# A change to a kernel

A Trainium2 kernel in raw Bass. Each change is traced through the code before it is run; then its result is given, and at the end why.

## The inputs

From the reference program:

~~~python
D_MODEL = 1024
BATCH = 1
SEQ = 512
DEPTH = 1
CHUNK = 64
N_META = 16
Q_BLOCK = 128
ATT_HEADS = 8
ATT_HEAD_DIM = 64
ATT_WIDTH = ATT_HEADS * ATT_HEAD_DIM
SSM_WIDTH = 512
SSM_GROUP = 16
SSM_GROUPS = SSM_WIDTH // SSM_GROUP
SSM_STATE = 64
N_BRANCHES = 2
IN_COLS = 3 * ATT_WIDTH + ATT_HEADS + SSM_WIDTH + N_BRANCHES * D_MODEL
SPLIT_IDX = [ATT_WIDTH, 2 * ATT_WIDTH, 3 * ATT_WIDTH, 3 * ATT_WIDTH + ATT_HEADS,
             3 * ATT_WIDTH + ATT_HEADS + SSM_WIDTH]
PEER_HEADS = 8
N_KEYS = 128
N_EXPERTS = N_KEYS * N_KEYS
PEER_TOPK = 16
KEY_DIM = 256
HALF_KEY = KEY_DIM // 2
RMS_EPS = 1e-6
NEG_INF = -1e30
kernel_name = "hybrid_fox_s5_peer_block"
~~~

The reference program's inputs, by name, type and shape:

~~~text
x: float32 [1, 512, 1024]
meta_tokens: float32 [16, 1024]
mix_norm_g: float32 [1, 1024]
w_in: float32 [1, 1024, 4104]
b_forget: float32 [1, 8]
b_gate: float32 [1, 2048]
w_att_branch: float32 [1, 512, 1024]
ssm_a_re: float32 [1, 32, 64]
ssm_a_im: float32 [1, 32, 64]
ssm_log_dt: float32 [1, 32]
ssm_b_re: float32 [1, 32, 64, 16]
ssm_b_im: float32 [1, 32, 64, 16]
ssm_c_re: float32 [1, 32, 16, 64]
ssm_c_im: float32 [1, 32, 16, 64]
ssm_d: float32 [1, 32, 16]
w_glu_val: float32 [1, 512, 1024]
w_glu_gate: float32 [1, 512, 1024]
w_out: float32 [1, 1024, 1024]
ffn_norm_g: float32 [1, 1024]
w_query: float32 [1, 1024, 2048]
sub_keys: float32 [1, 8, 2, 128, 128]
expert_u: float32 [1, 16384, 1024]
expert_v: float32 [1, 16384, 1024]
out_norm_g: float32 [1024]
~~~

## The kernel

This version passes the check below. Parts that the changes do not touch are left out, as marked.

~~~python
from contextlib import ExitStack
import math
import concourse.bass as bass
from concourse import mybir
ALU = mybir.AluOpType
ACT = mybir.ActivationFunctionType
AX = mybir.AxisListType
F32 = mybir.dt.float32
BF16 = mybir.dt.bfloat16
U32 = mybir.dt.uint32
F32R = mybir.dt.float32r
P = 128
D = 1024
DC = D // P
META = 16
SEQ = 512
L = META + SEQ
TT = SEQ // P
HEADS = 8
DH = 64
AW = HEADS * DH
AC = AW // P
SW = 512
SC = SW // P
GROUPS = 32
GCH = 16
ST = 64
NT = GROUPS * ST // P
PH = 8
HK = 2 * PH
NKEY = 128
TOPK = 16
HALF = SEQ // 2
EPS = 1e-6
NEG = -1e30
BANK = 512
X0 = BANK - L // 2
KEYS0 = [0 if META + (j + 1) * P <= BANK else X0 for j in range(TT)]
TWO_PI_HI = 6.28125
TWO_PI_LO = 2.0 * math.pi - 6.28125
ROUND = 1.5 * 2.0 ** 23
G_WORDS = P * HALF
SLOT = 1024
SMALL_LOADS = 12
WIDTH = [META + HALF, HALF]
FIRST = [0, META + HALF]
SKIP = [META, 0]
W0 = META + HALF
TILES = [(0, 1), (2, 3)]
TPH = TT // 2
O_COS, O_SIN = 0, NT * W0
O_WOUT = 0
O_TOPK = 0
O_KT = 2 * NT * W0
O_QT = [O_KT + AC * L, O_KT + AC * L + AC * HALF]
O_VX = O_QT[1] + AC * HALF
O_VM = O_VX + TT * AW
O_ATT = O_VM + AW
O_Z = O_ATT + AC * HALF
O_UT = [O_Z + SC * HALF, O_Z + SC * HALF + SC * W0]
O_P = O_UT[1] + SC * HALF
O_PT = O_P + 2 * L
O_SMALL = O_PT + 2 * 5 * P
O_CARRY = O_SMALL + 34 * NT
O_GATES = O_CARRY + 8 * NT
O_MERGED = O_GATES + 2 * DC * HALF
O_KEYS = O_MERGED + DC * HALF
O_NCUM = O_KEYS + HK * NKEY
O_PTMP = O_NCUM + L
O_GG = O_PTMP + 2 * HALF
assert O_GG + 3 * HALF <= G_WORDS
TEMP = 4 * D + 96
T_LOOP = 6 * W0 + 2 * HALF
RING = 8
NW1 = 6
SCORES = 4
CAND = TOPK + 7 * 8 + 8
SLOTS = 6
PICKS = PH * TOPK
ROWS = 4 * PICKS
ROWS_PER_STEP, ROWS_PER_MERGE, ROWS_BEFORE_QUERY = 3, 1, 16
FIRST_ROW_STEP = 1
LOOP_ROWS = (NT - FIRST_ROW_STEP) * ROWS_PER_STEP
EARLY = LOOP_ROWS + DC * ROWS_PER_MERGE + ROWS_BEFORE_QUERY
LATE = ROWS - EARLY
AHEAD = 9
def rows_by(n):
    return EARLY + min(LATE, (n + 1) * LATE // (P - 2))
def step_of(rows):
    return next(n for n in range(P) if rows_by(n) >= rows)
def hybrid_program(nc, x, meta, g_mix, g_ffn, g_ffn_row, g_out, w_u, w_k, w_q, w_v, w_f, w_g, b_f, b_g, w_att, w_val,
# ... lines 92 to 141 left out
    place, held, turns = {}, [0] * 4, 0
    before, bank_of, last = {}, {}, [[0, 0] for p in range(4)]
# ... lines 144 to 151 left out
        place[name] = (p, held[p])
        held[p] += 1
        before[name], bank_of[name] = max(last[p][b] for b in banks), banks[0]
        for b in banks:
            last[p][b] = held[p]
    with ExitStack() as ctx:
        sb = lambda name, shape, dt=F32: ctx.enter_context(nc.sbuf_tensor(name, shape, dt))
        sem = lambda name: ctx.enter_context(nc.semaphore(name))
        gate_all = sb("gate_all", [P, G_WORDS])
        chosen = sb("chosen", [P, 3, SEQ])
        cd = sb("cd", [P, 2, NT, 32])
        iota = sb("iota", [P, P])
        zerob = sb("zerob", [P, P], BF16)
        gmix = sb("gmix", [P, DC])
        gffn = sb("gffn", [P, DC])
        bgate = sb("bgate", [P, 2 * DC])
        dsk = sb("dsk", [P, SC])
        bfg = sb("bfg", [HEADS, 1])
        wf = sb("wf", [P, DC, HEADS])
        st = sb("st", [P, 64])
        hnT = sb("hnT", [P, DC, L])
        ring = sb("ring", [P, RING, SLOT])
        temp = sb("temp", [P, TEMP])
        ident = sb("ident", [P, P])
        identb = sb("identb", [P, P], BF16)
        maskb = sb("maskb", [P, P], BF16)
        one_head = sb("one_head", [P, HEADS], BF16)
        q_head = sb("q_head", [P, 2, P])
        y_odd = sb("y_odd", [P, HALF])
        gathered = ring[:, 0:SLOTS, :]
        xrow, fin = ring[:, SLOTS, :], ring[:, SLOTS + 1, :]
        u_in = temp[:, 0:2 * D].rearrange("p (s n) -> p s n", s=2)
        v_in = temp[:, 2 * D:4 * D].rearrange("p (s n) -> p s n", s=2)
        act = [hnT[:, b, 0:HALF] for b in range(2)]
        marks = [hnT[:, 4 + b, 0:HALF].bitcast(BF16).rearrange("p (e t) -> p e t", t=4) for b in range(2)]
        numbers = hnT[:, 6, 0:HALF].bitcast(BF16).rearrange("p (e t) -> p e t", t=4)
        gate_sel = hnT[:, 7, 0:HALF]
        spare = [cd[:].rearrange("p a b c -> p (a b c)")[:, b * HALF:(b + 1) * HALF] for b in range(4)]
        spare += [hnT[:, 2 + b, 0:HALF] for b in range(2)] + [chosen[:, 2, HALF:SEQ]]
        weighed = [spare[n] if n < len(spare) else act[n % 2] for n in range(P)]
        idx = chosen[:, 0, 0:HALF].bitcast(U32)
        wsel = chosen[:, 0, HALF:SEQ]
        first_key = chosen[:, 1, 0:HALF]
        second_key = chosen[:, 1, HALF:HALF + HALF // 2].bitcast(BF16)
        gate_chosen = chosen[:, 2, 0:HALF]
        oh1 = v_in.rearrange("p s (b t e) -> p (s b) t e", b=2, t=4)
        oh2 = [u_in[:, s, b * 512:(b + 1) * 512].rearrange("p (t e) -> p t e", t=4) for s in range(2) for b in range(2)]
        x_dram = nc.dram_tensor("x_dram", [P, D], F32, kind="Internal").ap()
        h1_dram = nc.dram_tensor("h1_dram", [TT, P, D], F32, kind="Internal").ap()
        lower = [ctx.enter_context(nc.psum_tensor(f"pair{p}", [P, 1024], F32)) for p in range(2)]
        upper = ctx.enter_context(nc.psum_tensor("pair23", [P, 2048], F32))
        pairs = [lower[0][:, :], lower[1][:, :], upper[:, 0:1024], upper[:, 1024:2048]]
        u_out = [upper[:, s * BANK:s * BANK + HALF] for s in range(2)]
        junk = upper[:, 2 * BANK:4 * BANK]
        def shaped(v, shape):
            if len(shape) == 1:
                return v
            if len(shape) == 2:
                return v.rearrange("p (a b) -> p a b", a=shape[0])
            if len(shape) == 3:
                return v.rearrange("p (a b c) -> p a b c", a=shape[0], b=shape[1])
            return v.rearrange("p (a b c d) -> p a b c d", a=shape[0], b=shape[1], c=shape[2])
        def region(off, *shape):
            return shaped(gate_all[:, off:off + math.prod(shape)], shape)
        ecos, esin = region(O_COS, NT, W0), region(O_SIN, NT, W0)
        wout = region(O_WOUT, DC, D)
        kT, qT = region(O_KT, AC, L), [region(O_QT[hf], AC, HALF) for hf in range(2)]
        vx, vm = region(O_VX, TT, AW), region(O_VM, AW)
        attT, zT = region(O_ATT, AC, HALF), region(O_Z, SC, HALF)
        uT = [region(O_UT[hf], SC, WIDTH[hf]) for hf in range(2)]
        prob, probT = region(O_P, 2, L), region(O_PT, 2, 5, P)
        small, carry = region(O_SMALL, 34, NT), region(O_CARRY, 8, NT)
        gates, merged = region(O_GATES, 2 * DC, HALF), region(O_MERGED, DC, HALF)
        keysT = region(O_KEYS, HK, NKEY)
        fgate = region(O_ATT, 2, L)
        ncum = gate_all[0:HEADS, O_ATT + 2 * L:O_ATT + 3 * L]
        ncum_parts = region(O_NCUM, L // 2).bitcast(BF16)
        y_hold = [region(O_NCUM + L // 2, HALF), y_odd[:, :]]
        second_part = fgate[0:HEADS, 0, 0:L // 2].bitcast(BF16)
        ptmp = region(O_PTMP, SLOT)
        gg_sig, val_gated = region(O_GG, 2, HALF), [region(O_GG + 2 * HALF, HALF), region(O_PT, HALF)]
        x_first, x_meta = region(O_GATES, TT, D), region(O_KEYS, D)
        gain = region(O_GATES, D)
        braw, bd = region(O_MERGED, 4, NT, GCH), region(O_MERGED + 4 * NT * GCH, 2, NT, 32)
        bprod = chosen[:, 0, :].rearrange("p (a b c) -> p a b c", a=2, b=NT)
        bT = chosen[:, 1:3, :].rearrange("p a (q s) -> p a q s", q=4)
        G = region(0, P, HALF)
        gout = cd[:].rearrange("p a b c -> p (a b c)")
# ... lines 240 to 248 left out
            def take(name, *shape):
                n = math.prod(shape)
                w[name] = shaped(base[:, at[0]:at[0] + n], shape)
                at[0] += n
# ... lines 253 to 307 left out
        lists_ready, topf_ready, cand_ready = sem("lists_ready"), sem("topf_ready"), sem("cand_ready")
        eighths_ready, split_ready = sem("eighths_ready"), sem("split_ready")
        places_ready, pick_done = sem("places_ready"), sem("pick_done")
        gates_raw, gates_exp = sem("gates_raw"), sem("gates_exp")
        idx_ready, chosen_ready = sem("idx_ready"), sem("chosen_ready")
        numbers_ready = sem("numbers_ready")
        oh2_marked, oh1_ready, oh2_ready, onehot_free, gmat_free = (
            sem("oh2_marked"), sem("oh1_ready"), sem("oh2_ready"), sem("onehot_free"), sem("gmat_free"))
        sel_gelu, row_done = sem("sel_gelu"), sem("row_done")
        row_landed = [sem(f"row_landed{i}") for i in range(SLOTS)]
        u_landed = [sem(f"u_landed{i}") for i in range(2)]
        v_landed = [sem(f"v_landed{i}") for i in range(2)]
        u_product, v_product = sem("u_product"), sem("v_product")
        gelu_done, w_ready = sem("gelu_done"), sem("w_ready")
# ... lines 322 to 325 left out
        def vacant(eng, name):
            if before[name]:
                eng.wait_ge(psum_drained[place[name][0]], before[name])
        def filled(eng, name):
            p, k = place[name]
            eng.wait_ge(psum_filled[p], k + 1)
        def drained(eng, name):
            p, k = place[name]
            eng.wait_ge(psum_drained[p], k + 1)
# ... lines 335 to 337 left out
        def product(name):
            p, k = place[name]
            return psum_filled[p], k + 1
        def branches(hf, kinds):
            weights = {"att": w_att, "gg": w_gg, "val": w_val}
            return [((kind, hf, c), weights[kind][c], product((kind, hf, c))) for c in range(DC) for kind in kinds]
        def projections(kind, w, hf):
            return [((kind, hf, c), w[c], product((kind, hf, c))) for c in range(w.shape[0])]
        def values(hf):
            return [(("wv", hf, s), w_v[:, 2 * s:2 * s + 2, :].rearrange("p k n -> p (k n)"),
                     (wv_read, 3 * hf + s + 1) if s < 3 else product(("v", hf))) for s in range(4)]
# ... lines 349 to 370 left out
        def load_weight(sp, which, n):
            loads, slots, landed = rings[which]
            name, src, _ = loads[n]
            s = n % len(slots)
            if n >= len(slots):
                sp.wait_ge(*loads[n - len(slots)][2])
            sp.dma_start(slots[s][:, 0:src.shape[1]], src).then_inc(landed[s], 16)
# ... lines 378 to 380 left out
        def _(sp):
# ... lines 382 to 396 left out
            def residual_in(i):
                if i < TPH:
                    filled(sp, ("y", 1, NT - 1))
                sp.dma_start(h_tile[i % 2], x[i * P:(i + 1) * P, :]).then_inc(x_landed[i % 2], 16)
            def residual_out(i):
                sp.wait_ge(h1_ready, i + 1)
                sp.dma_start(h1_dram[i], h_tile[i % 2]).then_inc(h1_stored, 16)
# ... lines 404 to 447 left out
            def load_u(n):
                if n >= AHEAD + 2:
                    sp.wait_ge(u_product, n - AHEAD - 1)
                sp.dma_start(u_in[:, n % 2, :], expert_u[n]).then_inc(u_landed[n % 2], 16)
            def load_v(n):
                if n >= 2:
                    sp.wait_ge(v_product, n - 1)
                sp.dma_start(v_in[:, n % 2, :], expert_v[n]).then_inc(v_landed[n % 2], 16)
            sp.wait_ge(onehot_free, 4 + HALF // 4)
            load_v(0)
            load_v(1)
            load_u(AHEAD)
            load_u(AHEAD + 1)
            for n in range(P + 1):
                if AHEAD + 2 <= n < P:
# ... lines 463 to 481 left out
            sp.wait_ge(u_product, P - AHEAD)
            sp.dma_start(u_in[:, 0, :], h1_dram[3]).then_inc(res_landed[3], 16)
            for i, src in ((1, fin), (2, xrow), (3, u_in[:, 0, :])):
                sp.wait_ge(out_ready, i + 1)
# ... lines 486 to 488 left out
        def _(pool):
            steps = [0]
            def chain(ins):
                steps[0] += 1
                ins.then_inc(pool_step, 1)
                pool.wait_ge(pool_step, steps[0])
            chain(pool.memset(ident[:], 0.0))
# ... lines 496 to 609 left out
            def gather_to(limit):
                for g in range(issued[0], min(limit, ROWS)):
                    tile, pick_no, part = g // (2 * PICKS), g % PICKS, (g // PICKS) % 2
                    if g >= SLOTS:
                        pool.wait_ge(row_done, g - SLOTS + 1)
                    at = tile * PICKS + pick_no
                    pool.indirect_dma_start(out=gathered[:, g % SLOTS, :], out_offset=None,
                                            in_=(expert_rows, expert_v_rows)[part],
                                            in_offset=bass.IndirectOffsetOnAxis(ap=idx[:, at:at + 1], axis=0))\
                        .then_inc(row_landed[g % SLOTS], 16)
                issued[0] = max(issued[0], limit)
# ... lines 621 to 629 left out
        def _(pe):
            pe.wait_ge(consts_ready, 1)
            def transposes(name, src, rows):
                vacant(pe, name)
                for c in range(DC):
                    mm = pe.transpose(pair(name)[:, c * P:c * P + rows], src[0:rows, c * P:(c + 1) * P], ident[0:rows, 0:rows])
                mm.then_inc(full_sem(name), 1)
            def project(name, rhs, kc, lo, width):
                vacant(pe, name)
                slot, landed, v = weight_at[name]
                pe.wait_ge(landed, v)
                w = slot.rearrange("p (k m) -> p k m", m=P)
                for c in range(kc):
                    mm = pe.matmul(pair(name)[:, 0:width], w[:, c, :], rhs[:, c, lo:lo + width],
                                   start=(c == 0), stop=(c == kc - 1))
                mm.then_inc(full_sem(name), 1)
            def gate_part(hf, n, part):
                name = ("gate", hf, n)
                slot, landed, v = weight_at[name]
                if part == 0:
                    vacant(pe, name)
                    pe.wait_ge(landed, v)
                w, lo = slot.rearrange("p (k m) -> p k m", m=P), FIRST[hf] + SKIP[hf]
                for c in (2 * part, 2 * part + 1):
                    mm = pe.matmul(pair(name)[:, 0:HALF], w[:, c, :], hnT[:, c, lo:lo + HALF],
                                   start=(c == 0), stop=(c == DC - 1))
                if part == 3:
                    mm.then_inc(full_sem(name), 1)
            def inputs(kind, hf, c):
                lo = SKIP[hf] if kind == "q" else 0
                project((kind, hf, c), hnT, DC, FIRST[hf] + lo, WIDTH[hf] - lo)
# ... lines 661 to 679 left out
            def b_times_u(hf, i):
                drained(pe, ("u", hf, i // 4))
                pe.wait_ge(b_chunk_ready, hf * NT + i + 1)
                for a, kind in enumerate(("bu_re", "bu_im")):
                    name = (kind, hf, i)
                    vacant(pe, name)
                    pe.matmul(pair(name)[:, 0:WIDTH[hf]], b_chunk[:, i % 4, a, :], uT[hf][:, i // 4, :],
                              start=True, stop=True).then_inc(full_sem(name), 1)
            def c_times_x(hf, i):
                name = ("y", hf, i)
                vacant(pe, name)
                y, c = pair(name)[:, 0:HALF], i - i % 4
                pe.wait_ge(state_ready, hf * NT + i + 1)
                four = [cd[:, a, c:c + 4, :].rearrange("p a b -> p (a b)") for a in range(2)]
                pe.matmul(y, four[0], xs[0], start=True, stop=False)
                pe.matmul(y, four[1], xs[1], start=False, stop=True).then_inc(full_sem(name), 1)
            def logits(j, h):
                n, at = META + (j + 1) * P, KEYS0[j]
# ... lines 698 to 703 left out
                S = pair(name)
# ... lines 705 to 710 left out
            def turn_prob(j, h):
                name = ("PT", j, h)
                vacant(pe, name)
                pe.wait_ge(prob_ready, j * HEADS + h + 1)
                pe.transpose(pair(name)[:, (j + 1) * P:(j + 2) * P], prob[:, h % 2, 0:P], ident[:])
                for s in range(j + 1):
                    mm = pe.transpose(pair(name)[:, s * P:(s + 1) * P],
                                      prob[:, h % 2, META + s * P:META + (s + 1) * P], ident[:])
                mm.then_inc(full_sem(name), 1)
            def times_v(j, h):
                o = ("O", j, h)
                vacant(pe, o)
                drained(pe, ("PT", j, h))
                O, both = pair(o)[:, 0:P], slice(h // 2 * P, (h // 2 + 1) * P)
                pe.matmul(O, vm[:, both], probT[:, h % 2, j + 1, :], start=True, stop=False)
                for s in range(j + 1):
                    mm = pe.matmul(O, vx[:, s, both], probT[:, h % 2, s, :], start=False, stop=(s == j))
                mm.then_inc(full_sem(o), 1)
            def mixer(hf):
                for c in range(AC):
                    drained(pe, ("k", hf, c))
                    drained(pe, ("q", hf, c))
                drained(pe, ("v", hf))
                if hf == 0:
                    b_times_u(0, 0)
                for i in range(NT + 1):
                    if i < NT:
                        logits(*heads[hf][i])
                    if i >= 1:
                        gate_part(hf, i - 1, 0)
                        turn_prob(*heads[hf][i - 1])
                        gate_part(hf, i - 1, 1)
                        times_v(*heads[hf][i - 1])
                        gate_part(hf, i - 1, 2)
                        if hf == 0:
                            c_times_x(0, i - 1)
                        gate_part(hf, i - 1, 3)
                    if hf == 0 and i + 1 < NT:
                        b_times_u(0, i + 1)
            def branch(kind, hf, c):
                if kind == "att":
                    project((kind, hf, c), attT, AC, 0, HALF)
                else:
                    project((kind, hf, c), (zT, uT[1])[hf], SC, 0, HALF)
# ... lines 755 to 770 left out
            def branches_last():
                for j, h in heads[1][-HEADS:]:
                    drained(pe, ("O", j, h))
                pe.wait_ge(z_ready, 2 * SC)
                for c in range(DC):
                    branch("att", 1, c)
                    branch("gg", 1, c)
                    branch("val", 1, c)
            def second_norm(i):
                pe.wait_ge(hn_ready, TT + 2 + i)
                transposes(("hn2", i), hn_tile[i % 2], P)
            def queries(hf):
                for i in TILES[hf]:
                    drained(pe, ("hn2", i))
                pe.wait_ge(keys_landed, 16)
                for kind, n in query_steps:
                    if kind == "qry":
                        project(("qry", hf, n), hnT, DC, FIRST[hf], HALF)
                        continue
                    name = ("sc", hf, n)
                    vacant(pe, name)
                    drained(pe, ("qry", hf, n))
                    for i in range(TPH):
                        mm = pe.matmul(pair(name)[:, i * P:(i + 1) * P], query_out[n % 2][:, i * P:(i + 1) * P],
                                       keysT[:, n, :], start=True, stop=True)
                    mm.then_inc(full_sem(name), 1)
# ... lines 797 to 872 left out
                mm.then_inc(full_sem(name), 1)
            for i in TILES[1]:
                second_norm(i)
            queries(1)
            for n in range(AHEAD):
                project(("ahead", n), hnT, DC, FIRST[1], HALF)
            pe.sem_inc(onehot_free, 4)
            pe.wait_ge(chosen_ready, 1)
            for a in range(3):
                name = ("idx", a)
                vacant(pe, name)
                for i in range(TPH):
                    mm = pe.transpose(pair(name)[:, i * P:(i + 1) * P],
# ... lines 886 to 889 left out
            def open_sums():
                for p in range(2):
                    for b in range(8):
                        pe.matmul(pairs[p][:, b * P:(b + 1) * P], zerob[:], zerob[:], start=True, stop=False,
                                  skip_group_check=True)
            def u_part(n):
                pe.wait_ge(u_landed[n % 2], 16 * ((n - AHEAD) // 2 + 1))
                pe.wait_ge(gelu_done, n - 1)
                for c in range(DC):
                    mm = pe.matmul(u_out[n % 2], u_in[:, n % 2, c * P:(c + 1) * P],
                                   hnT[:, c, FIRST[1]:L], start=(c == 0), stop=(c == DC - 1))
                mm.then_inc(u_product, 1)
            def v_part(n):
                pe.wait_ge(v_landed[n % 2], 16 * (n // 2 + 1))
                pe.wait_ge(w_ready, n + 1)
                for i in range(2):
                    for b in range(2):
                        mm = pe.matmul(pairs[i][:, b * 512:(b + 1) * 512], weighed[n][:, i * P:(i + 1) * P],
                                       v_in[:, n % 2, b * 512:(b + 1) * 512], start=False, stop=(n == P - 1),
                                       skip_group_check=True)
                    if n == P - 1:
                        mm.then_inc(acc_ready, 1)
                if n < P - 1:
                    mm.then_inc(v_product, 1)
            open_sums()
            with pe.Fori(0, HALF // 16) as it:
                for s in range(4):
                    g = it * 4 + s
                    pe.wait_ge(gmat_free, g + 1)
                    pe.wait_ge(oh2_ready, g + 3)
                    pe.wait_ge(oh1_ready, g + 1)
                    for t in range(4):
                        mm = pe.matmul(pairs[2 + s // 2][:, (s % 2) * 512 + t * P:(s % 2) * 512 + (t + 1) * P],
                                       oh2[s][:, t], oh1[:, s, t], start=True, stop=True)
                    mm.then_inc(onehot_free, 1)
            pe.wait_ge(gmat_free, 4 + HALF // 4)
            for n in range(P):
                if AHEAD <= n + 1 < P:
                    u_part(n + 1)
                v_part(n)
        @block.scalar
        def _(ac):
            def final(g, src, junk):
                ac.activation(junk, src, ACT.Square, accum_out=st[:, 9 + g:10 + g]).then_inc(squared, 1)
                ac.wait_ge(squared, g + 1)
                ac.activation(st[:, 25 + g:26 + g], st[:, 9 + g:10 + g], ACT.Sqrt, bias=epsc,
                              scale=1.0 / D).then_inc(root_ready, 1)
            steps = [0]
            def chain(ins):
                steps[0] += 1
                ins.then_inc(act_step, 1)
                ac.wait_ge(act_step, steps[0])
            def rms(tile, src, rows, junk):
                chain(ac.activation(junk, src, ACT.Square, accum_out=st[0:rows, tile:tile + 1]))
                ac.activation(st[0:rows, 16 + tile:17 + tile], st[0:rows, tile:tile + 1], ACT.Sqrt,
                              bias=epsc[0:rows, :], scale=1.0 / D).then_inc(root_ready, 1)
            def first_rms(i):
                rows = META if i == 0 else P
                ac.wait_ge(first_landed[i], 16)
                rms(i, x_meta[0:META, :] if i == 0 else x_first[:, i - 1, :], rows, temp[0:rows, 0:D])
            def evac(name, dst, cols, scale=1.0, rows=P):
                filled(ac, name)
                ac.activation(dst, pair(name)[0:rows, cols[0]:cols[1]], ACT.Copy, scale=scale).then_inc(free_sem(name), 1)
            def evac_u(hf, c):
                evac(("u", hf, c), uT[hf][:, c, :], (0, WIDTH[hf]))
            def evac_k(hf, c):
                evac(("k", hf, c), kT[:, c, FIRST[hf]:FIRST[hf] + WIDTH[hf]], (0, WIDTH[hf]))
            def evac_q(hf, c):
                evac(("q", hf, c), qT[hf][:, c, :], (0, HALF), scale=DH ** -0.5)
            def evac_v(hf):
                evac(("v", hf), vx[:, 2 * hf:2 * hf + 2, :].rearrange("p a b -> p (a b)"), (0, 2 * AW))
            def set_q_head(j, h):
                b = 64 * (h % 2)
                ac.activation(q_head[b:b + 64, h % 2, :], qT[j // 2][b:b + 64, h // 2, (j % 2) * P:(j % 2 + 1) * P],
                              ACT.Copy).then_inc(q_head_ready, 1)
            def set_b_chunk(i):
                q = slice(32 * (i % 4), 32 * (i % 4) + 32)
                ac.activation(b_chunk[q, i % 4], bT[q, :, i // 4, :], ACT.Copy).then_inc(b_chunk_ready, 1)
            def first_operands(hf):
                for c in range(AC):
                    drained(ac, ("q", hf, c))
                for i in range(2):
                    set_q_head(*heads[hf][i])
                if hf == 0:
                    for a in range(2):
                        drained(ac, ("B", a))
                    ac.wait_ge(b_zeroed, 1)
                    for i in range(4):
                        set_b_chunk(i)
            def next_b_chunk(n):
                filled(ac, ("bu_im", (n - 4) // NT, (n - 4) % NT))
                set_b_chunk(n % NT)
            def evac_y(hf, i):
                name, q, c = ("y", hf, i), 32 * (i % 4), i // 4
                filled(ac, name)
                if hf and i % 4 == 0 and c >= 2:
                    ac.wait_ge(skip_added, SC + c - 1)
                dst = y_hold[c % 2] if hf else zT[:, c, :]
                ac.activation(dst[q:q + 32, :], pair(name)[q:q + 32, 0:HALF], ACT.Copy).then_inc(free_sem(name), 1)
            def gelu_z(hf):
                z = (zT, uT[1])[hf]
                for c in range(SC):
                    ac.wait_ge(skip_added, hf * SC + c + 1)
                    ac.activation(z[:, c, :], z[:, c, :], ACT.Gelu).then_inc(z_ready, 1)
            def scale_prob(j, h):
                n = META + (j + 1) * P
                ac.wait_ge(rinv_ready, j * HEADS + h + 1)
                ac.activation(prob[:, h % 2, 0:n], prob[:, h % 2, 0:n], ACT.Copy,
                              scale=rinv[:, h % 2:h % 2 + 1]).then_inc(prob_ready, 1)
            def mixer(hf):
                for i in range(NT + 1):
# ... lines 1001 to 1014 left out
                    if i >= 1:
# ... lines 1016 to 1020 left out
                        ac.activation(probT[:, h % 2, 0:j + 2, :].rearrange("p a b -> p (a b)"),
                                      pair(name)[:, 0:(j + 2) * P], ACT.Copy).then_inc(free_sem(name), 1)
                        name, b = ("O", j, h), 64 * (h % 2)
                        filled(ac, name)
                        ac.activation(attT[b:b + 64, h // 2, (j % 2) * P:(j % 2 + 1) * P], pair(name)[b:b + 64, 0:P],
                                      ACT.Copy).then_inc(free_sem(name), 1)
                        if hf == 0:
                            evac_y(0, i - 1)
# ... lines 1029 to 1072 left out
            def places_to_float(hf, h):
                w = topk[hf]
                ac.wait_ge(lists_ready, hf * PH + h + 1)
                ac.activation(w["topf"][:, 2 * h:2 * h + 2].rearrange("p n i k -> p (n i k)"),
                              w["topi"][:, 2 * h:2 * h + 2].rearrange("p n i k -> p (n i k)"), ACT.Copy).then_inc(topf_ready, 1)
            def queries(hf):
                w = topk[hf]
                for i in TILES[hf]:
                    drained(ac, ("hn2", i))
                ac.wait_ge(h1_stored, 16 * 2 * (hf + 1))
                for kind, n in query_steps:
                    if kind == "qry":
                        if n >= 2:
                            filled(ac, ("sc", hf, n - 2))
                        evac(("qry", hf, n), query_out[n % 2], (0, HALF))
                    else:
                        if n >= SCORES:
                            ac.wait_ge(lists_ready, hf * PH + (n - SCORES) // 2 + 1)
                        evac(("sc", hf, n), w["score"][:, n % SCORES].rearrange("p i k -> p (i k)"), (0, HALF))
                        if n >= 3 and n % 2:
                            places_to_float(hf, (n - 3) // 2)
            def exp_gates(hf):
                gexp = topk[hf]["gexp"].rearrange("p h i k -> p (h i k)")
                ac.wait_ge(gates_raw, hf + 1)
                ac.activation(gexp, gexp, ACT.Exp).then_inc(gates_exp, 1)
# ... lines 1098 to 1135 left out
            evac_q(1, 3)
            first_operands(1)
            exp_gates(0)
            evac_v(1)
            mixer(1)
            queries(1)
            ac.sem_inc(gmat_free, 4)
            ac.sem_inc(oh2_ready, 2)
            def gelu_ahead(n):
                name = ("ahead", n)
                filled(ac, name)
                ac.activation(weighed[n], pair(name)[:, 0:HALF], ACT.Gelu).then_inc(free_sem(name), 1)
            for n in range(3):
                gelu_ahead(n)
            places_to_float(1, PH - 1)
            for n in range(3, 6):
                gelu_ahead(n)
            exp_gates(1)
            for n in range(6, AHEAD):
                gelu_ahead(n)
            ac.sem_inc(gelu_done, AHEAD)
            ac.activation(numbers, iota[:].unsqueeze(2).to_broadcast([P, P, 4]), ACT.Copy).then_inc(numbers_ready, 1)
            evac(("idx", 0), first_key, (0, HALF))
            evac(("idx", 1), second_key, (0, HALF))
            evac(("idx", 2), gate_chosen, (0, HALF))
            def widen(g, b):
                ac.wait_ge(oh2_marked, g + 1)
                ac.wait_ge(onehot_free, g + 1)
                ac.activation(oh2[b], marks[b % 2].rearrange("p e t -> p t e"), ACT.Copy).then_inc(oh2_ready, 1)
            def read_gates(g, b, place):
                ac.wait_ge(onehot_free, g + 5)
                ac.activation(G[:, :, place],
                              pairs[2 + b // 2][:, (b % 2) * 512:(b % 2 + 1) * 512].rearrange("p (t e) -> p e t", t=4),
                              ACT.Copy).then_inc(gmat_free, 1)
            widen(0, 0)
            widen(1, 1)
            with ac.Fori(0, HALF // 16 - 1) as it:
                for b in range(4):
                    widen(it * 4 + b + 2, (b + 2) % 4)
                    read_gates(it * 4 + b, b, bass.ds(it * 16 + b * 4, 4))
            for b in range(4):
                g = HALF // 4 - 4 + b
                if b < 2:
                    widen(g + 2, b + 2)
                read_gates(g, b, slice(4 * g, 4 * g + 4))
            def select_gelu(i):
                ac.wait_ge(row_done, (2 * i + 1) * PICKS)
                part = wsel[:, i * PICKS:(i + 1) * PICKS]
                ac.activation(part, part, ACT.Gelu).then_inc(sel_gelu, 1)
            for n in range(AHEAD, P):
                ac.wait_ge(u_product, n - AHEAD + 1)
# ... lines 1187 to 1196 left out
            for i, src in ((2, xrow), (3, u_in[:, 0, :])):
                ac.wait_ge(h2_ready, i - 1)
                final(i, src, v_in[:, i - 2, :])
        @block.vector
        def _(dve):
            steps = [0]
            def step(ins):
                steps[0] += 1
                ins.then_inc(dve_step, 1)
                return steps[0]
            def chain(ins):
                dve.wait_ge(dve_step, step(ins))
            def mul(out, a, b):
                return dve.tensor_tensor(out, a, b, ALU.mult)
            dve.memset(epsc, EPS).then_inc(dve_consts, 1)
            dve.memset(bd.rearrange("p a n c -> p (a n c)"), 0.0)
            dve.memset(vm, 0.0)
            chain(dve.memset(q_head[:], 0.0))
            dve.wait_ge(dve_consts, 1)
            def normalise(tile, src, dst, rows):
                dve.wait_ge(root_ready, tile + 1)
                chain(dve.reciprocal(st[0:rows, 32 + tile:33 + tile], st[0:rows, 16 + tile:17 + tile]))
                dve.tensor_scalar(dst, src, st[0:rows, 32 + tile:33 + tile], None, ALU.mult).then_inc(hn_ready, 1)
            def to_features(name, dst, rows, gain):
                filled(dve, name)
                mul(dst, pair(name).rearrange("p (c t) -> p c t", c=DC)[:, :, 0:rows],
                    gain[:, :].unsqueeze(2).to_broadcast([P, DC, rows])).then_inc(free_sem(name), 1)
            def first_norm(i):
                rows = META if i == 0 else P
                normalise(i, x_meta[0:META, :] if i == 0 else x_first[:, i - 1, :], hn_tile[i % 2][0:rows, :], rows)
            def first_features(i):
                rows, lo = (META, 0) if i == 0 else (P, META + (i - 1) * P)
                to_features(("hn", i), hnT[:, :, lo:lo + rows], rows, gmix)
            dve.wait_ge(gmix_landed, 16)
            first_norm(0)
# ... lines 1232 to 1237 left out
            S = lambda k: small[:, k, :]
# ... lines 1239 to 1272 left out
            for a, (p, q, op) in enumerate((((crb, 0), (cib, 1), ALU.subtract), ((crb, 1), (cib, 0), ALU.add))):
# ... lines 1274 to 1276 left out
                ins = dve.tensor_tensor(bd[64:P, a, :, GCH:32], bprod[64:P, 0], bprod[64:P, 1], op)
                chain(ins) if a == 0 else ins.then_inc(bd_ready, 1)
            first_features(3)
            first_features(4)
# ... lines 1281 to 1305 left out
            def row(g):
# ... lines 1307 to 1317 left out
                if part == 0:
                    dve.scalar_tensor_tensor(out=slot, in0=slot, scalar=1.0, in1=xrow, op0=ALU.mult, op1=ALU.mult,
                                             accum_out=wsel[:, at:at + 1]).then_inc(row_done, 1)
                else:
                    dve.scalar_tensor_tensor(out=fin, in0=slot, scalar=wsel[:, at:at + 1], in1=fin, op0=ALU.mult,
                                             op1=ALU.add).then_inc(row_done, 1)
                    dve.wait_ge(row_done, g + 1)
            def rows_to(limit):
                for g in range(emitted[0], limit):
                    row(g)
                emitted[0] = limit
# ... lines 1329 to 1356 left out
            def add_skip(hf, c):
                for i in range(4 * c, 4 * c + 4):
                    drained(dve, ("y", hf, i))
                z, y = (uT[1][:, c, :], y_hold[c % 2]) if hf else (zT[:, c, :], zT[:, c, :])
                dve.scalar_tensor_tensor(out=z, in0=uT[hf][:, c, SKIP[hf]:SKIP[hf] + HALF], scalar=dsk[:, c:c + 1],
                                         in1=y, op0=ALU.mult, op1=ALU.add).then_inc(skip_added, 1)
            def turn_carry():
                dve.wait_ge(turn_ready, 1)
                zr, zi, tr, ti = carry[:, 0, :], carry[:, 1, :], carry[:, 4, :], carry[:, 6, :]
                mul(carry[:, 2, :], zr, tr)
                mul(carry[:, 3, :], zr, ti)
                mul(carry[:, 5, :], zi, ti)
                chain(mul(carry[:, 7, :], zi, tr))
                dve.tensor_tensor(carry[:, 2, :], carry[:, 2, :], carry[:, 5, :], ALU.subtract)
                chain(dve.tensor_tensor(carry[:, 3, :], carry[:, 3, :], carry[:, 7, :], ALU.add))
            def mixer(hf):
                for i, (j, h) in enumerate(heads[hf]):
# ... lines 1374 to 1376 left out
                    dve.tensor_reduce(negmax[:, k:k + 1], pair(name)[:, KEYS0[j]:KEYS0[j] + n], AX.X, ALU.max,
                                      negate=True).then_inc(rowmax_ready, 1)
                    if hf == 0:
                        recur(0, i)
# ... lines 1381 to 1451 left out
            def find_lists(hf):
# ... lines 1453 to 1458 left out
                def pick_here(h):
                    dve.wait_ge(places_ready, hf * HK + 2 * h + 2)
                    dve.wait_ge(topf_ready, hf * PH + h + 1)
                    by_tile = pick[1].rearrange("p w (i k) -> p w i k", i=TPH)
                    chain(mul(by_tile, by_tile,
                              topf[:, 2 * h + 1].rearrange("p i w -> p w i").unsqueeze(3).to_broadcast([P, TOPK, TPH, TOPK])))
                    chain(dve.tensor_reduce(picked[:, 1, :, h, :], pick[1].rearrange("p w (i k) -> p i k w", i=TPH), AX.X, ALU.add))
                chain(dve.tensor_copy(which, iota[:, 0:TOPK].unsqueeze(2).to_broadcast([P, TOPK, TPH * TOPK])))
                def key_lists(n):
                    drained(dve, ("sc", hf, n))
                    chain(top16([(topv[:, n, i, :], topi[:, n, i, :], score[:, n % SCORES, i, :], work[:, i]) for i in range(TPH)]))
                for h in range(PH + 1):
# ... lines 1471 to 1486 left out
                    if g >= 0:
                        dve.wait_ge(split_ready, hf * PH + g + 1)
                        for a in range(2):
                            if g >= 1:
                                dve.wait_ge(pick_done, hf * picks_before(PH) + min(picks_before(g - 1) + a + 1, picks_before(g)))
                            dve.tensor_tensor(pick[a], w["place_ab"][:, a].unsqueeze(1).to_broadcast([P, TOPK, TPH * TOPK]), which,
                                              ALU.is_equal).then_inc(places_ready, 1)
                pick_here(PH - 1)
                dve.wait_ge(gates_exp, hf + 1)
# ... lines 1496 to 1526 left out
            mixer(1)
            rows_to(EARLY)
            find_lists(1)
            for a in range(3):
                drained(dve, ("idx", a))
            dve.wait_ge(numbers_ready, 1)
            with dve.Fori(0, HALF // 16) as it:
                for b in range(4):
                    g = it * 4 + b
                    dve.wait_ge(oh2_ready, g + 1)
                    key = second_key[:, bass.ds(it * 16 + b * 4, 4)].unsqueeze(1)
                    dve.tensor_tensor(marks[b % 2], numbers, key.to_broadcast([P, P, 4]), ALU.is_equal)\
                       .then_inc(oh2_marked, 1)
                    dve.wait_ge(onehot_free, g + 1)
                    for t in range(4):
                        at = it * 16 + b * 4 + t
                        ins = dve.tensor_scalar(oh1[:, b, t], iota[:], first_key[:, bass.ds(at, 1)],
                                                gate_chosen[:, bass.ds(at, 1)], ALU.is_equal, ALU.mult)
                    ins.then_inc(oh1_ready, 1)
            def add_residual(g, h, total):
                dve.wait_ge(res_landed[g], 16)
                dve.tensor_tensor(h, h, total, ALU.add).then_inc(h2_ready, 1)
            def final(g, h):
                dve.wait_ge(root_ready, 10 + g)
                chain(dve.reciprocal(st[:, 41 + g:42 + g], st[:, 25 + g:26 + g]))
                dve.scalar_tensor_tensor(out=h, in0=h, scalar=st[:, 41 + g:42 + g], in1=gout, op0=ALU.mult,
                                         op1=ALU.mult).then_inc(out_ready, 1)
            dve.wait_ge(gmat_free, 4 + HALF // 4)
            for n in range(P):
                if n >= AHEAD:
                    dve.wait_ge(gelu_done, n + 1)
                else:
                    drained(dve, ("ahead", n))
                mul(weighed[n], weighed[n], G[:, n, :]).then_inc(w_ready, 1)
                rows_to(rows_by(n))
                if n == step_of(2 * PICKS) + 2:
                    dve.wait_ge(gout_landed, 16)
                    final(0, fin)
            ends = ((2, xrow), (3, u_in[:, 0, :]))
            for i, h in ends:
                dve.wait_ge(acc_ready, i - 1)
                add_residual(i, h, pairs[i - 2])
            final(1, fin)
            for i, h in ends:
                final(i, h)
def kernel(**inputs):
# ... lines 1573 to 1576 left out
    def chunks(w):
        k, n = w.shape
        return w.reshape(k // P, P, n // P, P).transpose(2, 1, 0, 3).reshape(n // P, P, k)
    def rows(w):
        return w.reshape(w.shape[0] // P, P, -1).transpose(1, 0, 2)
    def states(w):
        return np.moveaxis(w.reshape((NT, 2 * ST) + w.shape[2:]), 1, 0)
# ... lines 1584 to 1608 left out
    for name, v in data.items():
        v = np.ascontiguousarray(v)
        arrays[f"in_{name}"] = v
        args.append(nc.dram_tensor(f"in_{name}", v.shape, mybir.dt.from_np(v.dtype), kind="ExternalInput").ap())
    args.append(nc.dram_tensor("out", (SEQ, D), F32, kind="ExternalOutput").ap())
# ... lines 1614 to 1617 left out
~~~

## The check

Each version is built for the chip and then run in the instruction-level simulator with its race detector on. The run must end, and the outputs must be finite and agree with the reference within bounds. A version can fail by a data race, a semaphore race, a deadlock, NaN or inf, wrong values, a read of memory that it has not written, or a refusal by the build. The simulator fills memory that was never written with NaN and refuses most reads of bytes that still belong to an earlier tile. The race detector takes semaphore waits and drains, with what follows from them, as order. Queue order serves between TensorE's matmuls and transposes, except in the row-tile case below; on another engine it does not order a compute instruction's write after an earlier compute instruction's read, whatever the distance. It also counts as data races, when nothing orders them, two engines on one PSUM bank and 32-partition quadrant, reads included; two matmuls from different row tiles of one tiling mode into one bank and quadrant; and two Pool instructions in which different Q7 cores both read or both write the same 16 partitions, the cores being counted from each operand's start partition. A wait on an engine's compute instruction covers its earlier compute instructions. Most reads of SBUF or PSUM bytes last written under another tensor's name are refused, padding included.

## Change 1, to the kernel above

~~~diff
--- before.py
+++ after.py
@@ -176,26 +176,25 @@
         identb = sb("identb", [P, P], BF16)
         maskb = sb("maskb", [P, P], BF16)
         one_head = sb("one_head", [P, HEADS], BF16)
-        q_head = sb("q_head", [P, 2, P])
-        y_odd = sb("y_odd", [P, HALF])
+        head_or_numbers = sb("head_or_numbers", [P, 2, HALF])
+        q_head = head_or_numbers[:, 0, :].rearrange("p (a b) -> p a b", a=2)
+        y_odd = head_or_numbers[:, 1, :]
         gathered = ring[:, 0:SLOTS, :]
         xrow, fin = ring[:, SLOTS, :], ring[:, SLOTS + 1, :]
         u_in = temp[:, 0:2 * D].rearrange("p (s n) -> p s n", s=2)
         v_in = temp[:, 2 * D:4 * D].rearrange("p (s n) -> p s n", s=2)
         act = [hnT[:, b, 0:HALF] for b in range(2)]
-        marks = [hnT[:, 4 + b, 0:HALF].bitcast(BF16).rearrange("p (e t) -> p e t", t=4) for b in range(2)]
-        numbers = hnT[:, 6, 0:HALF].bitcast(BF16).rearrange("p (e t) -> p e t", t=4)
-        gate_sel = hnT[:, 7, 0:HALF]
+        marks = [hnT[:, 4 + 2 * a:6 + 2 * a, 0:HALF].bitcast(BF16).rearrange("p a (e t) -> p a e t", t=8) for a in range(2)]
+        numbers = head_or_numbers[:].rearrange("p a b -> p (a b)").bitcast(BF16).rearrange("p (a e t) -> p a e t", a=2, t=8)
         spare = [cd[:].rearrange("p a b c -> p (a b c)")[:, b * HALF:(b + 1) * HALF] for b in range(4)]
         spare += [hnT[:, 2 + b, 0:HALF] for b in range(2)] + [chosen[:, 2, HALF:SEQ]]
         weighed = [spare[n] if n < len(spare) else act[n % 2] for n in range(P)]
         idx = chosen[:, 0, 0:HALF].bitcast(U32)
         wsel = chosen[:, 0, HALF:SEQ]
-        first_key = chosen[:, 1, 0:HALF]
-        second_key = chosen[:, 1, HALF:HALF + HALF // 2].bitcast(BF16)
+        both_keys = chosen[:, 1, 0:HALF].bitcast(BF16).rearrange("p (a t) -> p a t", a=2)
+        gate_sel = chosen[:, 1, HALF:SEQ]
         gate_chosen = chosen[:, 2, 0:HALF]
-        oh1 = v_in.rearrange("p s (b t e) -> p (s b) t e", b=2, t=4)
-        oh2 = [u_in[:, s, b * 512:(b + 1) * 512].rearrange("p (t e) -> p t e", t=4) for s in range(2) for b in range(2)]
+        oh1, oh2 = (v.rearrange("p s (t e) -> p s t e", t=8) for v in (v_in, u_in))
         x_dram = nc.dram_tensor("x_dram", [P, D], F32, kind="Internal").ap()
         h1_dram = nc.dram_tensor("h1_dram", [TT, P, D], F32, kind="Internal").ap()
         lower = [ctx.enter_context(nc.psum_tensor(f"pair{p}", [P, 1024], F32)) for p in range(2)]
@@ -226,7 +225,7 @@
         fgate = region(O_ATT, 2, L)
         ncum = gate_all[0:HEADS, O_ATT + 2 * L:O_ATT + 3 * L]
         ncum_parts = region(O_NCUM, L // 2).bitcast(BF16)
-        y_hold = [region(O_NCUM + L // 2, HALF), y_odd[:, :]]
+        y_hold = [region(O_NCUM + L // 2, HALF), y_odd]
         second_part = fgate[0:HEADS, 0, 0:L // 2].bitcast(BF16)
         ptmp = region(O_PTMP, SLOT)
         gg_sig, val_gated = region(O_GG, 2, HALF), [region(O_GG + 2 * HALF, HALF), region(O_PT, HALF)]
@@ -311,8 +310,8 @@
         gates_raw, gates_exp = sem("gates_raw"), sem("gates_exp")
         idx_ready, chosen_ready = sem("idx_ready"), sem("chosen_ready")
         numbers_ready = sem("numbers_ready")
-        oh2_marked, oh1_ready, oh2_ready, onehot_free, gmat_free = (
-            sem("oh2_marked"), sem("oh1_ready"), sem("oh2_ready"), sem("onehot_free"), sem("gmat_free"))
+        first_marked, second_marked, oh1_ready, oh2_ready, onehot_free, gmat_free = (
+            sem("first_marked"), sem("second_marked"), sem("oh1_ready"), sem("oh2_ready"), sem("onehot_free"), sem("gmat_free"))
         sel_gelu, row_done = sem("sel_gelu"), sem("row_done")
         row_landed = [sem(f"row_landed{i}") for i in range(SLOTS)]
         u_landed = [sem(f"u_landed{i}") for i in range(2)]
@@ -453,7 +452,7 @@
                 if n >= 2:
                     sp.wait_ge(v_product, n - 1)
                 sp.dma_start(v_in[:, n % 2, :], expert_v[n]).then_inc(v_landed[n % 2], 16)
-            sp.wait_ge(onehot_free, 4 + HALF // 4)
+            sp.wait_ge(onehot_free, 2 + HALF // 8)
             load_v(0)
             load_v(1)
             load_u(AHEAD)
@@ -876,7 +875,7 @@
             queries(1)
             for n in range(AHEAD):
                 project(("ahead", n), hnT, DC, FIRST[1], HALF)
-            pe.sem_inc(onehot_free, 4)
+            pe.sem_inc(onehot_free, 2)
             pe.wait_ge(chosen_ready, 1)
             for a in range(3):
                 name = ("idx", a)
@@ -913,16 +912,15 @@
                     mm.then_inc(v_product, 1)
             open_sums()
             with pe.Fori(0, HALF // 16) as it:
-                for s in range(4):
-                    g = it * 4 + s
+                for s in range(2):
+                    g = it * 2 + s
                     pe.wait_ge(gmat_free, g + 1)
-                    pe.wait_ge(oh2_ready, g + 3)
-                    pe.wait_ge(oh1_ready, g + 1)
-                    for t in range(4):
-                        mm = pe.matmul(pairs[2 + s // 2][:, (s % 2) * 512 + t * P:(s % 2) * 512 + (t + 1) * P],
-                                       oh2[s][:, t], oh1[:, s, t], start=True, stop=True)
+                    pe.wait_ge(oh2_ready, g + 2)
+                    pe.wait_ge(oh1_ready, g + 2)
+                    for t in range(8):
+                        mm = pe.matmul(pairs[2 + s][:, t * P:(t + 1) * P], oh2[:, s, t], oh1[:, s, t], start=True, stop=True)
                     mm.then_inc(onehot_free, 1)
-            pe.wait_ge(gmat_free, 4 + HALF // 4)
+            pe.wait_ge(gmat_free, 2 + HALF // 8)
             for n in range(P):
                 if AHEAD <= n + 1 < P:
                     u_part(n + 1)
@@ -1139,8 +1137,8 @@
             evac_v(1)
             mixer(1)
             queries(1)
-            ac.sem_inc(gmat_free, 4)
-            ac.sem_inc(oh2_ready, 2)
+            ac.sem_inc(gmat_free, 2)
+            ac.sem_inc(oh2_ready, 1)
             def gelu_ahead(n):
                 name = ("ahead", n)
                 filled(ac, name)
@@ -1154,30 +1152,28 @@
             for n in range(6, AHEAD):
                 gelu_ahead(n)
             ac.sem_inc(gelu_done, AHEAD)
-            ac.activation(numbers, iota[:].unsqueeze(2).to_broadcast([P, P, 4]), ACT.Copy).then_inc(numbers_ready, 1)
-            evac(("idx", 0), first_key, (0, HALF))
-            evac(("idx", 1), second_key, (0, HALF))
+            ac.activation(numbers.rearrange("p a e t -> p (a e) t"), iota[:].unsqueeze(2).to_broadcast([P, P, 8]), ACT.Copy).then_inc(numbers_ready, 1)
+            for a in range(2):
+                evac(("idx", a), both_keys[:, a, :], (0, HALF))
             evac(("idx", 2), gate_chosen, (0, HALF))
             def widen(g, b):
-                ac.wait_ge(oh2_marked, g + 1)
+                ac.wait_ge(second_marked, g + 1)
                 ac.wait_ge(onehot_free, g + 1)
-                ac.activation(oh2[b], marks[b % 2].rearrange("p e t -> p t e"), ACT.Copy).then_inc(oh2_ready, 1)
+                ac.activation(oh2[:, b].rearrange("p t (a e) -> p t a e", a=2), marks[1].rearrange("p a e t -> p t a e"),
+                              ACT.Copy).then_inc(oh2_ready, 1)
             def read_gates(g, b, place):
-                ac.wait_ge(onehot_free, g + 5)
-                ac.activation(G[:, :, place],
-                              pairs[2 + b // 2][:, (b % 2) * 512:(b % 2 + 1) * 512].rearrange("p (t e) -> p e t", t=4),
-                              ACT.Copy).then_inc(gmat_free, 1)
+                ac.wait_ge(onehot_free, g + 3)
+                ac.activation(G[:, :, place], pairs[2 + b].rearrange("p (t e) -> p e t", t=8), ACT.Copy).then_inc(gmat_free, 1)
             widen(0, 0)
-            widen(1, 1)
             with ac.Fori(0, HALF // 16 - 1) as it:
-                for b in range(4):
-                    widen(it * 4 + b + 2, (b + 2) % 4)
-                    read_gates(it * 4 + b, b, bass.ds(it * 16 + b * 4, 4))
-            for b in range(4):
-                g = HALF // 4 - 4 + b
-                if b < 2:
-                    widen(g + 2, b + 2)
-                read_gates(g, b, slice(4 * g, 4 * g + 4))
+                for b in range(2):
+                    widen(it * 2 + b + 1, (b + 1) % 2)
+                    read_gates(it * 2 + b, b, bass.ds(it * 16 + b * 8, 8))
+            for b in range(2):
+                g = HALF // 8 - 2 + b
+                if b == 0:
+                    widen(g + 1, 1)
+                read_gates(g, b, slice(8 * g, 8 * g + 8))
             def select_gelu(i):
                 ac.wait_ge(row_done, (2 * i + 1) * PICKS)
                 part = wsel[:, i * PICKS:(i + 1) * PICKS]
@@ -1211,7 +1207,7 @@
             dve.memset(epsc, EPS).then_inc(dve_consts, 1)
             dve.memset(bd.rearrange("p a n c -> p (a n c)"), 0.0)
             dve.memset(vm, 0.0)
-            chain(dve.memset(q_head[:], 0.0))
+            chain(dve.memset(q_head, 0.0))
             dve.wait_ge(dve_consts, 1)
             def normalise(tile, src, dst, rows):
                 dve.wait_ge(root_ready, tile + 1)
@@ -1530,19 +1526,20 @@
             for a in range(3):
                 drained(dve, ("idx", a))
             dve.wait_ge(numbers_ready, 1)
+            dve.sem_inc(oh1_ready, 1)
+            every = [P, 2, P // 2, 8]
             with dve.Fori(0, HALF // 16) as it:
-                for b in range(4):
-                    g = it * 4 + b
-                    dve.wait_ge(oh2_ready, g + 1)
-                    key = second_key[:, bass.ds(it * 16 + b * 4, 4)].unsqueeze(1)
-                    dve.tensor_tensor(marks[b % 2], numbers, key.to_broadcast([P, P, 4]), ALU.is_equal)\
-                       .then_inc(oh2_marked, 1)
+                for b in range(2):
+                    g = it * 2 + b
+                    tokens = bass.ds(it * 16 + b * 8, 8)
+                    for a, free, marked in ((1, oh2_ready, second_marked), (0, oh1_ready, first_marked)):
+                        dve.wait_ge(free, g + 1)
+                        dve.tensor_tensor(marks[a], numbers, both_keys[:, a, tokens].unsqueeze(1).unsqueeze(1).to_broadcast(every),
+                                          ALU.is_equal).then_inc(marked, 1)
+                    dve.wait_ge(first_marked, g + 1)
                     dve.wait_ge(onehot_free, g + 1)
-                    for t in range(4):
-                        at = it * 16 + b * 4 + t
-                        ins = dve.tensor_scalar(oh1[:, b, t], iota[:], first_key[:, bass.ds(at, 1)],
-                                                gate_chosen[:, bass.ds(at, 1)], ALU.is_equal, ALU.mult)
-                    ins.then_inc(oh1_ready, 1)
+                    mul(oh1[:, b].rearrange("p t (a e) -> p t a e", a=2), marks[0].rearrange("p a e t -> p t a e"),
+                        gate_chosen[:, tokens].unsqueeze(2).unsqueeze(2).to_broadcast([P, 8, 2, P // 2])).then_inc(oh1_ready, 1)
             def add_residual(g, h, total):
                 dve.wait_ge(res_landed[g], 16)
                 dve.tensor_tensor(h, h, total, ALU.add).then_inc(h2_ready, 1)
@@ -1551,7 +1548,7 @@
                 chain(dve.reciprocal(st[:, 41 + g:42 + g], st[:, 25 + g:26 + g]))
                 dve.scalar_tensor_tensor(out=h, in0=h, scalar=st[:, 41 + g:42 + g], in1=gout, op0=ALU.mult,
                                          op1=ALU.mult).then_inc(out_ready, 1)
-            dve.wait_ge(gmat_free, 4 + HALF // 4)
+            dve.wait_ge(gmat_free, 2 + HALF // 8)
             for n in range(P):
                 if n >= AHEAD:
                     dve.wait_ge(gelu_done, n + 1)
~~~

### Trace

1. The diff in order.
   - `q_head` and `y_odd` become halves of `head_or_numbers` [P, 2, 256].
   - `marks` become two [P, 2, 64, 8] bf16 views of `hnT` rows 4-5 and 6-7. `numbers` moves onto `head_or_numbers`.
   - `first_key` and `second_key` become bf16 `both_keys` on `chosen[:, 1, 0:256]`. `gate_sel` moves from `hnT` row 7 to `chosen[:, 1, 256:512]`.
   - `oh1` and `oh2` become [P, 2, 8, 128]. `y_hold` follows `y_odd`.
   - `oh2_marked` is replaced by `second_marked` and `first_marked`.
   - SP waits for `onehot_free` 2 + 32. PE seeds it with 2 and runs two groups of eight tokens per trip.
   - ACT seeds `gmat_free` 2 and `oh2_ready` 1, and `widen` and `read_gates` handle eight tokens.
   - DVE seeds `oh1_ready` 1 and builds `oh1` from `marks[0]` times the gate. The final DVE and PE waits become 34.

2. Sizes. `q_head` held 256 floats and `y_odd` 256; the new tensor holds 512, so SBUF does not grow. `numbers` needs 128·8 = 1024 bf16, which is 512 floats. Each `marks` view is two rows of 512 bf16, 64·8 per row, with a row step of 528 floats or 1056 bf16. `both_keys` is 512 bf16 split into 2·256. `oh1[:, b]` is 8·128 = 1024 floats. All fit.

3. Are the values preserved? `numbers[p,a,e,t]` is `iota[64a+e]`. Keys and iota values are at most 127, exact in bf16. `oh2[:, b]` viewed as "p t (a e)" receives `marks[1]` as "p t a e", so place 64a+e matches. `oh1` multiplies a 0 or 1 mark by the fp32 gate into fp32, equal to the old is_equal-then-mult. The matmul is still `oh2` by `oh1`, and block t of 128 columns lands in `G[:, :, place]` through "p (t e) -> p e t". Same values.

4. Are the operands legal? The compare uses [P, 2, 64, 8] on all three operands, with the key widened from [P,8] to [P,1,1,8]. The product uses [P, 8, 2, 64] with the gate as [P,8,1,1]. Each has three free dimensions, the same rank as `by_tile` times `topf`. `widen` has three free dimensions on ACT, within the four-dimensional operand layout that the Trainium skill's SBUF page gives. Partitions stay in dim 0 everywhere. Every element starts at a multiple of its size.

5. PSUM. Group g writes `pairs[2 + g%2]`: eight blocks of 128 columns, four per bank, none crossing a bank. For g=0 PE needs `gmat_free` 1, for g=1 it needs 2, both from the seed. For g=2 it needs 3, that is `read_gates(0)`. `read_gates(g)` waits for `onehot_free` g+3, which is seed 2 plus g+1 PE groups. While ACT reads one pair, PE may write only the other, which lies in other banks. Each matmul is its own group with `start=True`, so the bits of a bank cleared by the next block harm nothing, as the Trainium skill's PSUM page says that bits, not data, are cleared.

6. Could PE write pair 3 in group 1 before older contents are drained? Group 0 already needs `oh1_ready` 2, hence the first product, which DVE issues after `drained` for all three "idx" names. It also needs `oh2_ready` 2, from `widen(0)`, behind which stand all `gelu_ahead` calls; `widen` waits on `second_marked`, set after those DVE waits. Both older uses are closed.

7. `marks[1]` handoff. DVE g=0 needs `oh2_ready` 1 (seed). `widen(0)` needs `second_marked` 1 and `onehot_free` 1. DVE g=1 needs `oh2_ready` 2, the completion of `widen(0)`, so the single buffer is not overwritten early. At g=17 it needs 18 = seed plus widens 0 to 16. PE group g asks g+2, exactly `widen(g)`.

8. `marks[0]` is written and read on DVE, and is single too. Does anything order the next write after the product's read? The write at g waits on `oh1_ready` g+1; with the seed, g=1 needs 2, so product 0 has completed. The read after write is closed by `dve.wait_ge(first_marked, g + 1)`. The completion wait is needed, since the VectorE page says DRAIN alone does not make a same-engine dependency safe, and it is there.

9. `oh1` and `oh2` have two slots. Product or widen 2 needs `onehot_free` 3, PE group 0. Product 31 needs 32, that is PE groups 0 to 29, and slot 1 was last read by group 29. Correct. PE group 31 needs `oh1_ready` 33: seed plus 32 products.

10. ACT loop. After `widen(0, 0)`, trips 0 to 14 do widen 1, read 0, up to widen 30, read 29. The tail has g=30: widen(31, 1), read(30, 0) at 240:248; then read(31, 1) at 248:256. Parity (b+1)%2 matches g. That is 32 widens, 32 reads.

11. Cycle? `widen(2)` waits for PE group 0, which needs widen 0 and product 0. PE group 1 needs widen 1, issued before read 0. PE group 2 needs read 0, issued before widen 2. DVE g=2 needs widen 1. In a middle trip, widen g+1 needs PE group g-1, whose needs (widen g-1, read g-3) lie earlier in ACT order. No cycle. `onehot_free` and `gmat_free` end at 34, matching the SP, PE and DVE waits.

12. Semaphore race? `oh1_ready` and `first_marked` are raised only by DVE, `oh2_ready` and `gmat_free` only by ACT, `onehot_free` only by PE. Each threshold above the seed equals the full count of increments up to the wanted one, and those within it are met by the seed, so no substitute increment can satisfy a wait.

13. Old users of `head_or_numbers`. ACT writes `numbers` after `queries(1)`, where it waits for score products that PE issued after the last `logits`; the PE reads of `q_head` are therefore over. `y_odd` was read by `add_skip(1, 1)` and `(1, 3)`, and `gelu_z(1)` waits on those through `skip_added`; its products feed `branches_last` before the score products. The `numbers` write covers all 512 floats before any read, under one name.

14. `gate_sel` on `chosen[:, 1, 256:]` overlaps `bT`. When is `bT` last read? By `set_b_chunk` for half 1, which feeds the ("y", 1, 15) product. SP takes that before `residual_in(0)`, hence before the second norm and scores of half 0. Selected gates of half 0 derive from those scores, so their write comes later. The exact writer is in left-out lines of `find_lists` or Pool. The range does not meet `both_keys` (0:256) or `weighed[6]` (`chosen[:, 2, 256:]`).

15. `marks[1]` now covers `hnT` row 7, columns 0:256. Its former content, `gate_sel`, is gone, and half 1 features begin at column 272, so late projections and `u_part` are untouched. Rows 0 to 3 hold `act` and the spares. SP reloads of `u_in` and `v_in` follow `onehot_free` 34, after PE's last read.

16. Weighing. The riskiest new access is the single `marks[0]` rewritten by DVE every group, closed by `dve.wait_ge(free, g + 1)` on the seeded `oh1_ready`. Next is the moved `gate_sel`, ordered by its data dependence. No fault was found in the printed lines, so the forecast is a pass.

Verdict before the run: it passes the check (chance of passing: 88 in 100).

### Result

The version passed the check. It also gave the right result on a Trainium2 chip.

## Why change 1 passed

A near version deadlocked:

~~~text
DeadlockException: Deadlock detected!
simulate(): machine quiescent with 17 timeline(s) still parked — deadlock:
  core 0 I-12528: parked on SemWait { wait: SyncWait { sync_type: semaphore, id: 204, ant_name: Some("gelu_done"), wait_mode: sem_ge_imm, wait_value: Some(10), wait_reg: None }, receive_overhead_ns: 7 }
  core 0 I-2496: parked on SemWait { wait: SyncWait { sync_type: semaphore, id: 191, ant_name: Some("row_done"), wait_mode: sem_ge_imm, wait_value: Some(101), wait_reg: None }, receive_overhead_ns: 8 }
[cut]
~~~

From that version to this one:

~~~diff
--- before.py
+++ after.py
@@ -453,5 +453,5 @@
                     sp.wait_ge(v_product, n - 1)
                 sp.dma_start(v_in[:, n % 2, :], expert_v[n]).then_inc(v_landed[n % 2], 16)
-            sp.wait_ge(onehot_free, 4 + HALF // 4)
+            sp.wait_ge(onehot_free, 2 + HALF // 8)
             load_v(0)
             load_v(1)
~~~

The riskiest point is the recount of shared totals. Groups go from four to eight tokens, so `onehot_free` now ends at 2 + 32 = 34: `pe.sem_inc(onehot_free, 2)` plus one increment in each of 16 · 2 groups. Every waiter on the total must drop from 4 + 64 = 68 to 34.

The near version differs only in SP, which kept `sp.wait_ge(onehot_free, 4 + HALF // 4)`. It could never reach `load_v(0)` or `load_u(AHEAD)`. Without the former, PE parks in `v_part(0)` on `v_landed[0]` and never reaches `u_part(9)`, which would have no data without the latter either. So `u_product` stays 0, and ACT cannot raise `gelu_done` above its seed of 9. DVE at n = 9 therefore parks on `gelu_done` 10, as the message shows.

Its other line fits too. `rows_by(8)` = 69 + 9 · 443 // 126 = 100, so `row_done` stops at 100 while Pool waits for 101 before gather 106. The cut message does not print SP's own wait, but both values follow from it.

In the passing version `sp.wait_ge(onehot_free, 2 + HALF // 8)` asks for 34, which PE's last group supplies. It also still holds the loads into `v_in` and `u_in` until PE has read `oh1` and `oh2`. The rule, from the code: a wait above the sum of all increments never ends.

The trace in hindsight. The forecast was right. Step 11 decided it: it found that `onehot_free` and `gmat_free` "end at 34, matching the SP, PE and DVE waits", which is the place where the near version broke. Step 15 adds why SP must wait there at all. The pass settles, for the simulator's checks, the doubt left in step 14 about the unprinted writer of `gate_sel`, and the reuse of `y_odd` in step 13, whose `add_skip`, `gelu_z` and `branches_last` calls stand partly in left-out lines. It also settles that the build accepts the operands of step 4.

To carry over. When a loop's group size changes, recount the seed plus all increments of each semaphore and compare the total with every wait on it, those of engines outside the loop, such as the DMA issuer, included.
